# A change to a kernel

A Trainium2 kernel in raw Bass. Each change is traced through the code before it is run; then its result is given, and at the end why.

## The inputs

From the reference program:

~~~python
D_MODEL = 1024
BATCH = 1
SEQ = 1024
DEPTH = 1
GRID_W = 64
CTX_LEN = 256
CHUNK = 64
EPS = 1e-6
NEG_BIG = -1e30
ML_HEADS = 4
ML_QK = D_MODEL // 8
ML_V = D_MODEL // 4
GLA_HEADS = 4
GLA_QK = D_MODEL // 8
GLA_V = D_MODEL // 4
GLA_RANK = 16
GLA_TAU = 16.0
CONV_K = 3
N_GROUPS = 4
EXPERTS_PER_GROUP = 4
N_EXPERTS = N_GROUPS * EXPERTS_PER_GROUP
TOP_K = 2
D_EXPERT = D_MODEL // 2
MOE_BLOCK = 128
ML_QK_W = ML_HEADS * ML_QK
ML_V_W = ML_HEADS * ML_V
GLA_QK_W = GLA_HEADS * GLA_QK
GLA_V_W = GLA_HEADS * GLA_V
IN_SIZES = (ML_QK_W, ML_QK_W, ML_V_W, ML_V_W, 4 * ML_HEADS,
            GLA_QK_W, GLA_QK_W, GLA_V_W, GLA_V_W, 2 * GLA_RANK,
            D_MODEL, D_MODEL)
IN_WIDTH = sum(IN_SIZES)
kernel_name = 'hybrid_mlstm_gla_hmoe_dit'
_drawn_inputs = setup_inputs
def setup_inputs(seed: int = 0) -> dict:
    key = jax.random.key(seed)
    ks = jax.random.split(key, 26)
    def nrm(k, shape, scale):
        return jax.random.normal(k, shape, jnp.float32) * scale
    L = DEPTH
    d = D_MODEL
    inv = d ** -0.5
    gate_offset = jnp.array([0.0, 3.0], jnp.float32)[None, None, :, None]
    return {
        'x': nrm(ks[0], (BATCH, SEQ, d), 1.0),
        'c': nrm(ks[1], (BATCH, d), 1.0),
        'ctx': nrm(ks[2], (BATCH, CTX_LEN, d), 1.0),
        'c_ctx': nrm(ks[3], (d,), 1.0),
        'w_mod': nrm(ks[4], (L, d, 6 * d), 0.5 * inv),
        'b_mod': nrm(ks[5], (L, 6 * d), 0.01),
        'g_norm1': 1.0 + nrm(ks[6], (L, d), 0.1),
        'w_in': nrm(ks[7], (L, d, IN_WIDTH), inv),
        'ml_conv': nrm(ks[8], (L, CONV_K, CONV_K, 2 * ML_QK_W), 1.0 / CONV_K),
        'ml_conv_b': nrm(ks[9], (L, 2 * ML_QK_W), 0.01),
        'b_mgate': (nrm(ks[10], (L, 2, 2, ML_HEADS), 0.1) + gate_offset).reshape(L, 4 * ML_HEADS),
        'ml_norm': 1.0 + nrm(ks[11], (L, ML_V_W), 0.1),
        'gla_w2': nrm(ks[12], (L, 2, GLA_RANK, GLA_QK_W), GLA_RANK ** -0.5),
        'gla_b2': nrm(ks[13], (L, 2, GLA_QK_W), 0.01),
        'gla_norm': 1.0 + nrm(ks[14], (L, GLA_V_W), 0.1),
        'w_proj_m': nrm(ks[15], (L, ML_V_W, d), ML_V_W ** -0.5),
        'w_proj_g': nrm(ks[16], (L, GLA_V_W, d), GLA_V_W ** -0.5),
        'w_out': nrm(ks[17], (L, d, d), inv),
        'g_norm2': 1.0 + nrm(ks[18], (L, d), 0.1),
        'w_grp': nrm(ks[19], (L, d, N_GROUPS), inv),
        'b_grp': nrm(ks[20], (L, N_GROUPS), 0.01),
        'w_rexp': nrm(ks[21], (L, d, N_EXPERTS), inv),
        'b_rexp': nrm(ks[22], (L, N_EXPERTS), 0.01),
        'w_up': nrm(ks[23], (L, N_EXPERTS, d, 2 * D_EXPERT), inv),
        'w_down': nrm(ks[24], (L, N_EXPERTS, D_EXPERT, d), D_EXPERT ** -0.5),
        'g_final': 1.0 + nrm(ks[25], (d,), 0.1),
    }
def setup_inputs(seed=0):
    import zlib
    import numpy as np
    out = dict(_drawn_inputs(seed))
    spreads = {}
    factors = {'ctx': 4.483,
     'c_ctx': 6.714,
     'b_mod': 4.567,
     'ml_conv_b': 23.532,
     'ml_norm': 4.913,
     'gla_w2': 2.827,
     'gla_b2': 27.295,
     'gla_norm': 4.153,
     'b_grp': 36.402,
     'b_rexp': 33.886}
    for name, (base, spread) in spreads.items():
        noise = np.random.default_rng([zlib.crc32(name.encode()), seed]).standard_normal(out[name].shape)
        drawn = base * np.exp(spread * noise) if base else spread * noise
        out[name] = __import__('jax').numpy.asarray(drawn.astype(out[name].dtype))
    for name, factor in factors.items():
        out[name] = (out[name] * factor).astype(out[name].dtype)
    return out
~~~

## The kernel

This version passes the check below. Parts that the changes do not touch are left out, as marked.

~~~python
from contextlib import ExitStack
import concourse.bass as bass
from concourse import mybir
F32 = mybir.dt.float32
F32R = mybir.dt.float32r
I32 = mybir.dt.int32
ALU = mybir.AluOpType
ACT = mybir.ActivationFunctionType
AX = mybir.AxisListType
P = 128
D = 1024
KD = D // P
SEQ = 1024
CTX = 256
T = CTX + SEQ
NT = T // P
NC = CTX // P
NL = SEQ // P
GRID_W = 64
GRID_H = SEQ // GRID_W
HEADS = 4
DK = 128
DV = 256
# ... lines 24 to 33 left out
BLOCKS = (SEQ * TOP_K + EXPERTS * (P - 1)) // P
# ... lines 35 to 39 left out
COLS = 512
# ... lines 41 to 123 left out
def front(nc, m, sem, w):
    NB = 6 * D // COLS
    SLOTS = 3
    COLUMN_BLOCKS = 4
    with ExitStack() as ctx:
        sb = lambda n, s, dt=F32: ctx.enter_context(nc.sbuf_tensor(n, s, dt))
        wt = sb("fr_w", [P, SLOTS, KD, COLS])
# ... lines 131 to 140 left out
        st = sb("fr_stat", [P, NT, 3])
# ... lines 142 to 146 left out
        (c_loaded, c_ready, first_ready, masks_built, rows_done, row_ready, out_done, out_moved, a1_ready, stat,
         xn_ready, turned, scaled, split_hi, split_lo) = (
            sem(f"fr_{n}") for n in (
                "c_loaded", "c_ready", "first_ready", "masks_built", "rows_done", "row_ready", "out_done",
# ... lines 151 to 159 left out
        def _(sp):
            def load(n):
                if n >= SLOTS:
                    sp.wait_ge(rows_done, n - SLOTS + 1)
                sp.dma_start(wt[:, n % SLOTS, :, :], wsrc[:, :, n * COLS:(n + 1) * COLS])\
# ... lines 165 to 188 left out
        def _(act):
            def load_x(t):
                if t >= 2:
                    act.wait_ge(xn_ready, t - 1)
                src = w["ctx"][0, t * P:(t + 1) * P, :] if t < NC else w["x"][0, (t - NC) * P:(t - NC + 1) * P, :]
                act.dma_start(xt[:, t % 2, :], src).then_inc(x_loaded[t % 2], 16)
            def normalise(t):
                j = t % 2
                act.wait_ge(x_loaded[j], 16 * (t // 2) + 16)
                act.activation(junk[:, :], xt[:, j, :], ACT.Square, accum_out=st[:, t, 0:1]).then_inc(stat, 1)
                act.wait_ge(stat, 3 * t + 1)
                act.activation(st[:, t, 1:2], st[:, t, 0:1], ACT.Ln, bias=m.eps[:, 0:1], scale=1.0 / D)\
                    .then_inc(stat, 1)
                act.wait_ge(stat, 3 * t + 2)
                act.activation(st[:, t, 2:3], st[:, t, 1:2], ACT.Exp, scale=-0.5).then_inc(stat, 1)
# ... lines 204 to 206 left out
                act.activation(xn[:, j, :], xt[:, j, :], ACT.Copy, scale=st[:, t, 2:3]).then_inc(xn_ready, 1)
                if t + 2 < NT:
                    load_x(t + 2)
            def move(n):
                act.wait_ge(out_done, n + 1)
                if n < COLUMN_BLOCKS:
                    act.activation(m.mod_col[:, 4 * n:4 * n + 4, :],
                                   out_ps[n % 2][:, 0:8].rearrange("p (c s) -> p c s", s=2), ACT.Copy)\
                        .then_inc(out_moved, 1)
                else:
                    if n - COLUMN_BLOCKS >= 2:
                        act.wait_ge(spread_stored[n % 2], 16 * ((n - COLUMN_BLOCKS) // 2))
                    act.activation(spread[:, n % 2, :], out_ps[n % 2][:, :], ACT.Copy).then_inc(out_moved, 1)
# ... lines 220 to 224 left out
            act.activation(c_act[:, :, :], c_raw[:, :, :], ACT.Silu).then_inc(c_ready, 1)
# ... lines 226 to 234 left out
        def _(pool):
            pool.affine_select(out=first[:, :], in_=m.ones[0:2, :], compare_op=ALU.is_equal, fill=0.0,
# ... lines 237 to 245 left out
        def _(pe):
            def rows(n):
# ... lines 248 to 250 left out
                for k in range(KD):
                    last = pe.matmul(rows_ps[n % 2][:, :], c_act[:, :, k], wt[:, n % SLOTS, k, :],
# ... lines 253 to 274 left out
            pe.wait_ge(c_ready, 1)
# ... lines 276 to 282 left out
        def _(dve):
# ... lines 284 to 290 left out
            def leave(t):
                stream = 1 if t < NC else 0
# ... lines 293 to 313 left out
def project_qk(nc, m, sem, w):
    IW = GRID_W + 2
    with ExitStack() as ctx:
        sb = lambda n, s, dt=F32: ctx.enter_context(nc.sbuf_tensor(n, s, dt))
# ... lines 318 to 327 left out
        (cleared, bias_loaded, hi_done, lo_done, made, small_left, image, left_g, tap, conv, done, m_stored,
         g_stored) = (
            sem(f"qk_{n}") for n in (
                "cleared", "bias_loaded", "hi_done", "lo_done", "made", "small_left", "image", "left_g", "tap", "conv",
# ... lines 332 to 337 left out
        pair = lambda s: (s - 1) // 2
        is_k = lambda s: pair(s) >= HEADS
# ... lines 340 to 343 left out
        def _(sp):
            def load(s):
                j = s % 2
                if s == 0:
                    sp.wait_ge(cleared, 1)
# ... lines 349 to 354 left out
                col = pair(s) * P + (QG if is_g(s) else QM)
                sp.dma_start(raw[:, j, :, :], wsrc[:, :, col:col + P]).then_inc(w_loaded[j], 16)
            def store(s):
                h = pair(s) % HEADS
                if is_m(s):
                    sp.wait_ge(done, pair(s) + 1)
                    src, dst, arrived = acc, (m.km_d if is_k(s) else m.qm_d), m_stored
                else:
                    sp.wait_ge(left_g, pair(s) + 1)
# ... lines 364 to 369 left out
            sp.wait_ge(cleared, 2)
# ... lines 371 to 385 left out
        def _(pool):
            pool.memset(raw[:, 0, :, :], 0.0).then_inc(cleared, 1)
            pool.wait_ge(cleared, 1)
            pool.memset(bias[:, :], 0.0).then_inc(cleared, 1)
            pool.wait_ge(cleared, 2)
            pool.memset(img[:, :], 0.0).then_inc(cleared, 1)
            pool.memset(line[:, :], 0.0).then_inc(cleared, 1)
        @block.tensor
        def _(pe):
            for s in range(NTILES):
# ... lines 396 to 399 left out
                elif is_m(s - 2):
                    pe.wait_ge(image, pair(s - 2) + 1)
                elif is_g(s - 2):
                    pe.wait_ge(left_g, pair(s - 2) + 1)
# ... lines 404 to 412 left out
        def _(act):
            def weight_hi(s):
# ... lines 415 to 418 left out
                act.activation(w_hi[:, j, :, :], raw[:, j, :, :], ACT.Copy).then_inc(hi_done, 1)
            def leave(s):
# ... lines 421 to 428 left out
                elif is_m(s):
                    if s == 1:
                        act.wait_ge(cleared, 4)
                    else:
                        act.wait_ge(conv, pair(s))
                    v = img[:, :].rearrange("p (y x) -> p y x", x=IW)
                    ins = act.activation(v[:, 1:GRID_H + 1, 1:GRID_W + 1],
                                         ps[j][:, 0:SEQ].rearrange("p (y x) -> p y x", x=GRID_W), ACT.Copy)
                    if is_k(s):
                        ins = act.activation(line[:, 1:CTX + 1], ps[j][:, SEQ:SEQ + CTX], ACT.Copy)
                    ins.then_inc(image, 1)
                else:
                    if pair(s):
                        act.wait_ge(g_stored, 16 * pair(s))
                    scale = 1.0 if is_k(s) else float(DK) ** -0.5
                    ins = act.activation(plain[:, CTX:T], ps[j][:, 0:SEQ], ACT.Copy, scale=scale)
                    if is_k(s):
                        ins = act.activation(plain[:, 0:CTX], ps[j][:, SEQ:SEQ + CTX], ACT.Copy)
                    ins.then_inc(left_g, 1)
            def silu(s):
                n = pair(s)
# ... lines 450 to 464 left out
        def _(dve):
# ... lines 466 to 470 left out
            def convolve(s):
                n = pair(s)
# ... lines 473 to 505 left out
def project_rows(nc, m, sem, w):
    PS = 4
    PLAN = [(VM, m.vals[0]), (VG, m.vals[1])]
    with ExitStack() as ctx:
        sb = lambda n, s, dt=F32: ctx.enter_context(nc.sbuf_tensor(n, s, dt))
# ... lines 511 to 563 left out
        def _(act):
            for n in range(NT * NB):
# ... lines 566 to 568 left out
                act.activation(stage[:, n % PS, :], ps[n % PS][:, :], ACT.Copy).then_inc(moved, 1)
# ... lines 570 to 579 left out
def gate_rows(nc, m, sem, w):
    R = GATE_ROWS
    with ExitStack() as ctx:
        sb = lambda n, s: ctx.enter_context(nc.sbuf_tensor(n, s, F32))
# ... lines 584 to 591 left out
        dec = sb("gr_dec", [R, NT])
# ... lines 593 to 604 left out
        def _(sp):
            for dst, src in ((m.km, m.km_d), (m.qm, m.qm_d)):
# ... lines 607 to 618 left out
        def _(act):
# ... lines 620 to 626 left out
            then(act.activation(tmp[:, :], tmp[:, :], ACT.Exp, scale=-1.0))
            then(act.activation(tmp[:, :], tmp[:, :], ACT.Ln, bias=1.0))
            act.wait_ge(step, 13)
            then(act.activation(emt[:, :], mx[:, :], ACT.Exp, scale=-1.0))
# ... lines 631 to 633 left out
            then(act.activation(dec[:, :], dec[:, :], ACT.Exp))
        @block.vector
        def _(dve):
# ... lines 637 to 661 left out
            then(dve.tensor_copy(prev[BW, 0:NC - 1], mv[BW, 1:NC, 0]))
            then(dve.tensor_copy(prev[BW, NT - 1:NT], mv[BW, 0:1, 0]))
            then(dve.tensor_copy(prev[BW, NC:NT - 1], mv[BW, NC + 1:NT, 0]))
# ... lines 665 to 673 left out
            dve.tensor_tensor(dec[:, :], end[:, :], prev[:, :], ALU.add).then_inc(step, 1)
# ... lines 675 to 679 left out
            dve.tensor_copy(m.dec_all[:, :, :], decps[:, :, :]).then_inc(moved, 1)
            dve.wait_ge(moved, 9)
        @block.tensor
        def _(pe):
# ... lines 684 to 688 left out
            for r in range(2 * HEADS):
                last = pe.matmul(decps[:, r, :], m.row_of[:, r, :], dec[:, :], start=True, stop=True)
            last.then_inc(turned, 1)
STEPS = 2 * NT
FIRST_OUT = 2 * NC
OUTS = STEPS - FIRST_OUT
# ... lines 695 to 697 left out
def chunk_of(u):
    i = u // 2
    if u % 2 == 0:
        return i
    return NC - 1 - i if i < NC else NT - 1 + NC - i
def first_visit(u):
    return u // 2 < NC + NL // 2
def visit_of_other(u):
    i = NT - 1 + NC - u // 2
    return 2 * i + 1 - u % 2
class GateUnits:
    GATE_COLS = (OM, RG, MGM, MGG)
    def __init__(self, nc, m, ctx, sem, w, tag, half):
        sb = lambda n, s, dt=F32: ctx.enter_context(nc.sbuf_tensor(f"{tag}_{n}", s, dt))
# ... lines 712 to 719 left out
        (self.hi_done, self.lo_done, self.made, self.kept, self.left, self.plus, self.logged, self.gate,
         self.ready) = (
            sem(f"{tag}_u_{n}") for n in (
                "hi_done", "lo_done", "made", "kept", "left", "plus", "logged", "gate", "ready"))
# ... lines 724 to 731 left out
    def high(self, act, g):
# ... lines 733 to 737 left out
        act.activation(self.w_hi[:, g % 2, :, :], self.raw[:, g % 2, :, :], ACT.Copy).then_inc(self.hi_done, 1)
# ... lines 739 to 759 left out
    def take(self, act, g):
# ... lines 761 to 763 left out
        if self.is_silu(g):
            act.wait_ge(self.stored[g % 2], 16 * (g // 2))
            act.activation(self.out[:, g % 2, :], self.ps[:, :], ACT.Copy).then_inc(self.kept, 1)
        act.activation(self.e[:, g % 2, :], self.ps[:, :], ACT.Exp, scale=-1.0).then_inc(self.left, 1)
# ... lines 768 to 771 left out
    def finish(self, act, g):
# ... lines 773 to 778 left out
        if self.is_silu(g):
            act.activation(e, e, ACT.Exp, scale=-1.0).then_inc(self.gate, 1)
        else:
            if g >= 2:
                act.wait_ge(self.stored[g % 2], 16 * (g // 2))
            act.activation(out, e, ACT.Exp, scale=-1.0).then_inc(self.ready, 1)
    def scale(self, pool, g):
        if self.is_silu(g):
            out = self.out[:, g % 2, :]
            pool.wait_ge(self.kept, g % KD + 1)
# ... lines 789 to 791 left out
        sp.wait_ge(self.ready, g + 1)
        rows = slice(g % KD * P, (g % KD + 1) * P)
        sp.dma_start(self.m.gates[g // KD, rows, self.half * HALF:(self.half + 1) * HALF], self.out[:, g % 2, :])\
            .then_inc(self.stored[g % 2], 16)
    def all_stored(self, sp):
        for j in range(2):
            sp.wait_ge(self.stored[j], 16 * (UNITS // 2))
def mlstm_scan(nc, m, sem, w):
    SC = float(DK) ** -0.5
# ... lines 801 to 826 stand in the diff
        @block.sync
        def _(sp):
# ... lines 829 to 836 stand in the diff
                    sp.wait_ge(qi_ready, n - 1)
                src = m.scan_rows[d, c - NC:c - NC + 1].rearrange("c q h t -> c (q h t)")
                sp.dma_start(rows[:, d, :, :].rearrange("p q n -> p (q n)"), src.partition_broadcast(P))\
                    .then_inc(rows_loaded[d], 16)
            def store_h(u):
                d, c, n = u % 2, chunk_of(u), u - FIRST_OUT
                sp.wait_ge(h_left, n + 1)
                sp.dma_start(m.hm[(c - NC) * P:(c - NC + 1) * P, :], hm[:, d, :]).then_inc(h_stored[d], 16)
            units.load(sp, 0)
# ... lines 846 to 850 left out
            for u in range(STEPS):
# ... lines 852 to 857 left out
                if FIRST_OUT + 2 <= u + 2 < STEPS:
                    load_rows(u + 2)
                if u + 2 < STEPS:
                    load_v(u + 2)
                if n >= 1:
                    units.store(sp, 2 * n - 1)
                if n >= 0 and first_visit(u):
                    store_h(u)
            units.store(sp, UNITS - 2)
            units.store(sp, UNITS - 1)
            units.all_stored(sp)
            for d in range(2):
                sp.wait_ge(h_stored[d], 16 * FIRST_VISITS)
# ... lines 871 to 878 stand in the diff
                sign = 1 - 2 * d
                pool.affine_select(out=expo[:, d, :, :], in_=expo[:, d, :, :], compare_op=ALU.is_ge,
                                   fill=NEG_BIG, base=0, pattern=[[0, HEADS], [sign, P]],
                                   channel_multiplier=-sign).then_inc(masked, 1)
            def add_h(u):
                d, c, n = u % 2, chunk_of(u), u - FIRST_OUT
                pool.wait_ge(h_left, n + 1)
                pool.wait_ge(h_stored[1 - d], 16 * ((visit_of_other(u) - FIRST_OUT) // 2 + 1))
                pool.dma_start(m.hm[(c - NC) * P:(c - NC + 1) * P, :], hm[:, d, :], accum_op=ALU.add)\
# ... lines 888 to 890 left out
            for u in range(STEPS):
                n = u - FIRST_OUT
                if n >= 1:
                    units.plus_one(pool, 2 * n - 1)
                    units.scale(pool, 2 * n - 2)
                    units.low(pool, 2 * n + 1)
                if FIRST_OUT <= u + 1 < STEPS:
                    mask(u + 1)
                if n >= 0:
                    units.plus_one(pool, 2 * n)
                    if n >= 1:
                        units.scale(pool, 2 * n - 1)
# ... lines 903 to 907 left out
        def _(act):
            def leave(u):
                d, n = u % 2, u - FIRST_OUT
                act.wait_ge(den_ready, n + 1)
                if n >= 2:
                    before = n // 2
                    if before <= FIRST_VISITS:
                        act.wait_ge(h_stored[d], 16 * before)
                    else:
# ... lines 917 to 923 stand in the diff
            for u in range(FIRST_OUT, STEPS):
                d, n = u % 2, u - FIRST_OUT
                if n >= 1:
                    units.take(act, 2 * n - 1)
                    units.finish(act, 2 * n - 2)
                    units.high(act, 2 * n + 1)
                act.wait_ge(masked, n + 1)
                act.activation(expo[:, d, :, :], expo[:, d, :, :], ACT.Exp).then_inc(exp_ready, 1)
                units.take(act, 2 * n)
# ... lines 933 to 935 left out
                leave(u)
            units.take(act, UNITS - 1)
            units.finish(act, UNITS - 2)
            units.finish(act, UNITS - 1)
        @block.tensor
        def _(pe):
            def keys(u):
                if u:
                    pe.wait_ge(kw_ready, u)
# ... lines 945 to 1007 stand in the diff
                gcol = slice(32 * d, 32 * d + HEADS)
                return a[:, c, gcol].rearrange("p (h n) -> p h n", n=1).to_broadcast([P, HEADS, P])
            def weigh_keys(u):
                d = u % 2
                dve.wait_ge(keys_t, u + 1)
                dve.tensor_tensor(kw[:, d, :, :], heads(t_ps[:, :]), per_key(m.ws_col, chunk_of(u), d), ALU.mult)\
                    .then_inc(kw_ready, 1)
            def weigh_scores(u):
# ... lines 1016 to 1022 stand in the diff
                dve.wait_ge(rows_loaded[d], 16 * (n // 2) + 16)
                dve.tensor_tensor(expo[:, d, :, :], heads(rows[:, d, 0, :]), per_key(m.g_col, c, d), ALU.add)\
                    .then_inc(expo_ready, 1)
                dve.tensor_tensor(qi[:, d, :, :], m.qm[:, c - NC, :, :], heads(rows[:, d, 1, :]), ALU.mult)\
                    .then_inc(qi_ready, 1)
            def denominators(u):
                d, n = u % 2, u - FIRST_OUT
                dve.wait_ge(out_made, n + 1)
# ... lines 1031 to 1054 stand in the diff
                    weigh_keys(u)
                if n >= 0:
                    weigh_scores(u)
                if FIRST_OUT <= u + 1 < STEPS:
                    prepare(u + 1)
                if n >= 0:
                    denominators(u)
                if kept(u):
                    if u == 0:
                        dve.wait_ge(cleared, 2)
                    update(u)
def gla_scan(nc, m, sem, w):
    H = HEADS
# ... lines 1068 to 1071 left out
    with ExitStack() as ctx:
        sb = lambda n, s: ctx.enter_context(nc.sbuf_tensor(n, s, F32))
        bank = lambda n, k=1: ctx.enter_context(nc.psum_tensor(n, [P, k * 512], F32))
# ... lines 1075 to 1087 left out
        at = sb("gl_scores", [P, H * P])
# ... lines 1089 to 1091 left out
        z_ps = bank("gl_z_ps")
        lv_ps = [bank(f"gl_lv_ps{q}") for q in range(2)]
        o_ps, st_ps = bank("gl_o_ps", 2), bank("gl_st_ps", 2)
        units = GateUnits(nc, m, ctx, sem, w, "gl", 1)
        v_loaded, k_loaded, q_loaded, o_stored, o_added = ([sem(f"gl_{n}{d}") for d in range(2)] for n in (
            "v_loaded", "k_loaded", "q_loaded", "o_stored", "o_added"))
        q_exp = sem("gl_q_exp")
        half_loaded, w2_cleared, w2_loaded = sem("gl_half_loaded"), sem("gl_w2_cleared"), sem("gl_w2_loaded")
        (cleared, z_made, z_ready, z_abs, log_ready, la_ready, b_ready, ex_in, ex_ready, lv_in, lv_exp, qk_ready,
         qe_ready, ke_ready, dg_made, dg_left, lv_made, lv_left, turned, ket_ready, o_made, o_left, state_made,
         s_ready, decay_kept) = (
            sem(f"gl_{n}") for n in (
                "cleared", "z_made", "z_ready", "z_abs", "log_ready", "la_ready", "b_ready", "ex_in", "ex_ready",
                "lv_in", "lv_exp", "qk_ready", "qe_ready", "ke_ready", "dg_made", "dg_left", "lv_made", "lv_left",
                "turned", "ket_ready", "o_made", "o_left", "state_made", "s_ready", "decay_kept"))
        block = ctx.enter_context(nc.Block())
        heads = lambda ap: ap.rearrange("p (h n) -> p h n", h=H)
        kept = lambda u: u < STEPS - 2
# ... lines 1110 to 1129 left out
        def _(sp):
            def load_v(u):
                d, c, n = u % 2, chunk_of(u), u - FIRST_OUT
                if n >= 2:
                    sp.wait_ge(o_made, n - 1)
                if u >= 2:
                    sp.wait_ge(state_made, u - 1)
                sp.dma_start(v[:, d, :], m.vals[1, c * P:(c + 1) * P, :]).then_inc(v_loaded[d], 16)
            def load_kq(u):
                d, c, n = u % 2, chunk_of(u), u - FIRST_OUT
# ... lines 1140 to 1146 left out
                if n >= 0:
                    sp.dma_start(qc[:, d, :, :], m.qg_d[c - NC]).then_inc(q_loaded[d], 16)
            def store_o(u):
                d, c, n = u % 2, chunk_of(u), u - FIRST_OUT
                sp.wait_ge(o_left, n + 1)
                sp.dma_start(m.og[(c - NC) * P:(c - NC + 1) * P, :], og[:, d, :]).then_inc(o_stored[d], 16)
# ... lines 1153 to 1163 left out
            for u in range(STEPS):
# ... lines 1165 to 1173 left out
                if u + 2 < STEPS:
# ... lines 1175 to 1183 left out
        def _(pool):
            pool.memset(w2[:, :, :], 0.0).then_inc(w2_cleared, 1)
            pool.memset(smat[:, :, :], 0.0).then_inc(cleared, 1)
            pool.memset(kl[:, :, :, :], 0.0).then_inc(cleared, 1)
            def inter(u):
# ... lines 1189 to 1193 left out
                pool.tensor_tensor(qe[:, :, :], qc[:, d, :, :], heads(ex[:, Q_IN, :]), ALU.mult).then_inc(qe_ready, 1)
# ... lines 1195 to 1202 left out
            def add_o(u):
                d, c, n = u % 2, chunk_of(u), u - FIRST_OUT
                pool.wait_ge(o_left, n + 1)
                pool.wait_ge(o_stored[1 - d], 16 * ((visit_of_other(u) - FIRST_OUT) // 2 + 1))
                pool.dma_start(m.og[(c - NC) * P:(c - NC + 1) * P, :], og[:, d, :], accum_op=ALU.add)\
# ... lines 1208 to 1210 left out
            for u in range(STEPS):
# ... lines 1212 to 1214 left out
                if n >= 1:
                    units.plus_one(pool, 2 * n - 1)
                    units.scale(pool, 2 * n - 2)
# ... lines 1218 to 1220 left out
                if FIRST_OUT <= u + 1 < STEPS:
                    lower_levels(u + 1)
                if n >= 0:
                    units.plus_one(pool, 2 * n)
                    if n >= 1:
                        units.scale(pool, 2 * n - 1)
                    units.low(pool, 2 * n + 2)
            units.plus_one(pool, UNITS - 1)
            add_o(STEPS - 1)
        @block.scalar
        def _(act):
            def logs(u):
# ... lines 1233 to 1236 left out
                act.activation(l1p[:, d, :], l1p[:, d, :], ACT.Exp, scale=-1.0).then_inc(z_abs, 1)
                act.wait_ge(z_abs, 2 * u + 2)
                act.activation(l1p[:, d, :], l1p[:, d, :], ACT.Ln, bias=1.0).then_inc(log_ready, 1)
            def factors(u):
# ... lines 1241 to 1244 left out
                act.activation(ex[:, first:Q_IN, :], ex[:, first:Q_IN, :], ACT.Exp, scale=1.0 / TAU)\
                    .then_inc(ex_ready, 1)
                if kept(u):
                    if u >= 2:
                        act.wait_ge(s_ready, u - 1)
                    act.activation(decay[:, d, :], heads(b[:, d, :])[:, :, end:end + 1].rearrange("p h a -> p (h a)"),
                                   ACT.Exp, scale=1.0 / TAU).then_inc(decay_kept, 1)
                if n >= 0:
                    if n >= 1:
                        act.wait_ge(qe_ready, n)
                    act.activation(ex[:, Q_IN, :], b[:, d, :], ACT.Exp, scale=1.0 / TAU).then_inc(q_exp, 1)
                    act.wait_ge(lv_in, n + 1)
                    act.activation(ex[:, 0:FIRST, :], ex[:, 0:FIRST, :], ACT.Exp, scale=1.0 / TAU)\
                        .then_inc(lv_exp, 1)
            def keys_out(u):
                act.wait_ge(turned, u + 1)
                if u:
                    act.wait_ge(state_made, u)
                act.activation(ket[:, :, :], heads(z_ps[:, :]), ACT.Copy).then_inc(ket_ready, 1)
            def leave(u):
# ... lines 1265 to 1272 left out
                act.activation(og[:, d, :], o_ps[:, :], ACT.Copy).then_inc(o_left, 1)
# ... lines 1274 to 1278 left out
            for u in range(STEPS):
# ... lines 1280 to 1283 left out
                if kept(u):
# ... lines 1285 to 1288 left out
                if u + 1 < STEPS:
# ... lines 1290 to 1295 left out
                if u + 1 < STEPS:
                    factors(u + 1)
            units.take(act, UNITS - 1)
            leave(STEPS - 1)
# ... lines 1300 to 1302 left out
        def _(pe):
            def decays(u):
                d, c = u % 2, chunk_of(u)
                if u == 0:
                    pe.wait_ge(w2_loaded, 32)
                else:
                    pe.wait_ge(ket_ready, min(u, STEPS - 2))
# ... lines 1310 to 1320 left out
            def state_sum(u):
                d = u % 2
                pe.wait_ge(v_loaded[d], 16 * (u // 2) + 16)
# ... lines 1324 to 1326 left out
                for h in range(H):
                    last = pe.matmul(st_ps[:, h * DV:(h + 1) * DV], ket[:, h, :], v[:, d, h * DV:(h + 1) * DV],
                                     start=True, stop=True)
                last.then_inc(state_made, 1)
            def level(u, at_l):
# ... lines 1332 to 1335 left out
                elif n:
# ... lines 1337 to 1350 left out
            def outputs(u):
                d, n = u % 2, u - FIRST_OUT
                pe.wait_ge(v_loaded[d], 16 * (u // 2) + 16)
# ... lines 1354 to 1357 left out
                for h in range(H):
                    o = o_ps[:, h * DV:(h + 1) * DV]
                    pe.matmul(o, at[:, h * P:(h + 1) * P], v[:, d, h * DV:(h + 1) * DV], start=True, stop=False)
                    last = pe.matmul(o, qe[:, h, :], smat[:, d, h * DV:(h + 1) * DV], start=False, stop=True)
                last.then_inc(o_made, 1)
            decays(0)
            pe.wait_ge(cleared, 2)
            for u in range(STEPS):
                n = u - FIRST_OUT
                if kept(u):
# ... lines 1368 to 1371 left out
                else:
                    level(u, 0)
                    if u + 1 < STEPS:
# ... lines 1375 to 1383 left out
                    if kept(u):
# ... lines 1385 to 1392 left out
        def _(dve):
            def take_z(u):
                d = u % 2
                dve.wait_ge(z_made, u + 1)
                dve.tensor_tensor(heads(z[:, d, :]), heads(z_ps[:, :]),
# ... lines 1398 to 1408 left out
            def exponents(u):
# ... lines 1410 to 1416 left out
                dve.tensor_tensor(heads(ex[:, K_OUT, :]), heads(bd)[:, :, end:end + 1].to_broadcast([P, H, P]),
                                  heads(bd), ALU.subtract).then_inc(ex_in, 1)
            def key_factors(u):
# ... lines 1420 to 1424 left out
                dve.tensor_tensor(ke[:, :, :], kc[:, d, :, :], heads(ex[:, K_OUT, :]), ALU.mult).then_inc(ke_ready, 1)
            def level_factors(u, at_l):
# ... lines 1427 to 1432 left out
                elif at_l == EARLY:
# ... lines 1434 to 1436 left out
                e = parts(heads(ex[:, l, :]))
                dve.tensor_tensor(ql[:, l, :].rearrange("p (h j i) -> p h j i", h=H, i=hl),
                                  parts(qc[:, d, :, :])[:, q_half], e[:, q_half], ALU.mult)
                dve.tensor_tensor(parts(heads(kl[:, d, l, :]))[:, k_half], parts(kc[:, d, :, :])[:, k_half],
                                  e[:, k_half], ALU.mult).then_inc(qk_ready, 1)
            def take_diagonal(u):
# ... lines 1443 to 1446 left out
                dve.tensor_tensor(heads(at[:, :]), heads(o_ps[:, 0:H * P]),
# ... lines 1448 to 1460 left out
            def update(u):
                d, n = u % 2, u - FIRST_OUT
                dve.wait_ge(state_made, u + 1)
# ... lines 1464 to 1466 left out
                for h in range(H):
                    o = smat[:, d, h * DV:(h + 1) * DV]
                    last = dve.scalar_tensor_tensor(out=o, in0=o, scalar=decay[:, d, h:h + 1],
                                                    in1=st_ps[:, h * DV:(h + 1) * DV], op0=ALU.mult, op1=ALU.add)
# ... lines 1471 to 1474 left out
            dve.wait_ge(cleared, 2)
            key_factors(0)
            for u in range(STEPS):
# ... lines 1478 to 1481 left out
                if 1 <= u and kept(u - 1):
                    update(u - 1)
                if u + 1 < STEPS:
# ... lines 1485 to 1489 left out
                if u + 1 < STEPS:
# ... lines 1491 to 1495 left out
                if kept(u + 1):
# ... lines 1497 to 1500 left out
def mix_out(nc, m, sem, w):
    HF = SEQ // 2
    TH = NL // 2
    OG, ZX = 2, KD + 3
    with ExitStack() as ctx:
        sb = lambda n, s, dt=F32: ctx.enter_context(nc.sbuf_tensor(n, s, dt))
# ... lines 1507 to 1525 left out
        st = sb("mo_stat", [P, 4, 3, TH * HEADS])
# ... lines 1527 to 1555 left out
        def _(sp):
            def load_in(r):
# ... lines 1558 to 1560 left out
                for t in range(TH):
                    n = TH * hf + t
                    sp.dma_start(hin[:, t, :], (m.hm, m.og)[q][n * P:(n + 1) * P, :]).then_inc(in_loaded[t], 16)
# ... lines 1564 to 1645 left out
        def _(act):
            act.preload_act_table_set('natural_log_exp_and_others')
            def norms(r, pair):
                for t in (2 * pair, 2 * pair + 1):
                    act.wait_ge(in_loaded[t], 16 * r + 16)
                    for h in range(HEADS):
                        at = HEADS * t + h
                        last = act.activation(junk[:, (at % 8) * DV:(at % 8 + 1) * DV], hin[:, t, h * DV:(h + 1) * DV], ACT.Square,
                                              accum_out=st[:, r, 0, at:at + 1])
                last.then_inc(squares, 1)
                two = slice(2 * HEADS * pair, 2 * HEADS * (pair + 1))
                act.wait_ge(squares, 2 * (2 * r + pair) + 1)
                act.activation(st[:, r, 1, two], st[:, r, 0, two], ACT.Ln, bias=m.eps[:, 0:1], scale=1.0 / DV)\
                    .then_inc(squares, 1)
                act.wait_ge(squares, 2 * (2 * r + pair) + 2)
                act.activation(st[:, r, 2, two], st[:, r, 1, two], ACT.Exp, scale=-0.5).then_inc(rstd, 1)
            def weight_hi(u):
# ... lines 1663 to 1665 left out
                act.activation(w_hi[:, u % 2, :, :], w_raw[:, u % 2, :, :], ACT.Copy).then_inc(wh_done, 1)
            def branch_hi(g):
# ... lines 1668 to 1671 left out
                act.activation(br_hi[:, r % 2, g % KD, :], br[:, g % 2, :], ACT.Copy).then_inc(b_hi, 1)
            def leave(u):
                hf, q, b = where(u)
                if q == 1:
# ... lines 1676 to 1678 left out
                    act.activation(y_hi[:, b, :], zx[:, slot(hf, 0, b), :], ACT.Copy).then_inc(yh_done, 1)
                elif q == 2:
                    act.wait_ge(made, u + 1)
                    act.wait_ge(gt1_loaded, 16)
                    act.activation(zx[:, slot(hf, 2, b), :], ps[:, u % 3, :], ACT.Copy, scale=gt1[:, b:b + 1])\
                        .then_inc(x_left, 1)
            def tile_norm(i):
# ... lines 1686 to 1688 left out
                act.activation(st2[:, i, 1:2], st2[:, i, 0:1], ACT.Ln, bias=m.eps[:, 0:1], scale=1.0 / D)\
                    .then_inc(x_stat, 1)
                act.wait_ge(x_stat, 3 * i + 2)
                act.activation(st2[:, i, 2:3], st2[:, i, 1:2], ACT.Exp, scale=-0.5).then_inc(x_stat, 1)
            def tile_turned(i):
# ... lines 1694 to 1696 left out
                act.activation(h2t[:, :, :], ps[:, 3:5, :].rearrange("p a (k n) -> p (a k) n", n=P), ACT.Copy)\
# ... lines 1698 to 1737 left out
        def _(dve):
            def scale_in(r, pair):
                dve.wait_ge(rstd, 2 * r + pair + 1)
# ... lines 1741 to 1910 left out
def route(nc, m, sem, w):
# ... lines 1912 to 1914 left out
    WIDE = BLOCKS + 1
    with ExitStack() as ctx:
        sb = lambda n, s, dt=F32: ctx.enter_context(nc.sbuf_tensor(n, s, dt))
# ... lines 1918 to 1930 left out
        both = sb("rt_both", [P, N * E])
# ... lines 1932 to 1995 left out
        def _(act):
# ... lines 1997 to 2001 left out
            for q in range(2):
                act.wait_ge(first[q], 16)
                for at in (slice(0, PIECE // 2), slice(PIECE // 2, PIECE)):
                    act.activation(w_hi[:, q, at], raw[:, q, at], ACT.Copy).then_inc(m.hi_done[q], 1)
        @block.tensor
        def _(pe):
            pe.wait_ge(ranked, 1)
            pe.matmul(cum_ps[:, :], m.before[:, :], both[:, :], start=True, stop=True)
            pe.matmul(tot_ps[:, :], m.ones[:, :], both[:, :], start=True, stop=True).then_inc(built, 1)
# ... lines 2011 to 2125 left out
def experts(nc, m, sem, w):
    with ExitStack() as ctx:
        sb = lambda n, s, dt=F32: ctx.enter_context(nc.sbuf_tensor(n, s, dt))
        bank = lambda n, k=1: ctx.enter_context(nc.psum_tensor(n, [P, k * 512], F32))
# ... lines 2130 to 2252 left out
        def _(act):
            def split_hi(b, q):
# ... lines 2255 to 2257 left out
                for h in (slice(0, HALF), slice(HALF, PIECE)):
                    act.activation(hi[:, q, h], raw[:, q, h], ACT.Copy).then_inc(hi_done[q], 1)
            def x_hi(b):
                act.wait_ge(s["t_x"], b + 1)
                act.activation(xt_hi[:, :], x_ps[:, :], ACT.Copy).then_inc(s["x_hi"], 1)
# ... lines 2263 to 2318 left out
def combine(nc, m, sem, w):
    with ExitStack() as ctx:
        sb = lambda n, s: ctx.enter_context(nc.sbuf_tensor(n, s, F32))
# ... lines 2322 to 2325 left out
        st = sb("co_stat", [P, NL, 3])
# ... lines 2327 to 2346 left out
        def _(act):
            act.preload_act_table_set('natural_log_exp_and_others')
            for n in range(NL):
                act.wait_ge(x_loaded[n], 16)
                act.activation(junk[:, :], x[:, n, :], ACT.Square, accum_out=st[:, n, 0:1]).then_inc(squares, 1)
# ... lines 2352 to 2355 left out
                act.activation(st[:, n, 2:3], st[:, n, 1:2], ACT.Exp, scale=-0.5).then_inc(stat, 1)
# ... lines 2357 to 2363 left out
def build(nc, w, out, upto=99):
    m = Shared()
    top = ExitStack()
    with top:
# ... lines 2368 to 2376 left out
        def place(stack, name, shape, dt=F32, side="left"):
            return stack.enter_context(nc.sbuf_tensor(name, shape, dt, side=side))
# ... lines 2379 to 2384 left out
        m.vals = dram("vals", [2, T, D])
# ... lines 2386 to 2391 left out
        m.hm = dram("mlstm_out", [SEQ, D])
# ... lines 2393 to 2396 left out
        m.ones = place(top, "ones", [P, P])
        m.before = place(top, "before", [P, P])
# ... lines 2399 to 2471 left out
~~~

## The check

Each version is built for the chip and then run in the instruction-level simulator with its race detector on. The run must end, and the outputs must be finite and agree with the reference within bounds. A version can fail by a data race, a semaphore race, a deadlock, NaN or inf, wrong values, a read of memory that it has not written, or a refusal by the build. The simulator fills memory that was never written with NaN and refuses most reads of bytes that still belong to an earlier tile.

## Change 1, to the kernel above

~~~diff
--- before.py
+++ after.py
@@ -801,26 +801,29 @@
     with ExitStack() as ctx:
         sb = lambda n, s: ctx.enter_context(nc.sbuf_tensor(n, s, F32))
         bank = lambda n, k=1: ctx.enter_context(nc.psum_tensor(n, [P, k * 512], F32))
-        v = sb("ml_v", [P, 2, D])
+        WIDE = DV + 1
+        v = sb("ml_v", [P, 2, HEADS, WIDE])
         rows = sb("ml_rows", [P, 2, 2, HEADS * P])
         expo = sb("ml_expo", [P, 2, HEADS, P])
         wt = sb("ml_wt", [P, 2, HEADS, P])
         qi = sb("ml_qi", [P, 2, HEADS, P])
         kw = sb("ml_kw", [P, 2, HEADS, P])
         den = sb("ml_den", [P, 2, HEADS])
-        cmat = sb("ml_c", [P, 2, D])
-        nvec = sb("ml_n", [P, 2, HEADS])
+        cmat = sb("ml_c", [P, 2, HEADS, WIDE])
         hm = sb("ml_h", [P, 2, D])
-        s_ps, t_ps = bank("ml_s_ps"), bank("ml_t_ps")
-        num_ps, st_ps, small_ps = bank("ml_num_ps", 2), bank("ml_st_ps", 2), bank("ml_small_ps")
+        t_ps, num_ps, st_ps = bank("ml_t_ps"), bank("ml_num_ps", HEADS), bank("ml_st_ps", 2)
+        by_head = num_ps[:, :].rearrange("p (h n) -> p h n", h=HEADS)
+        num, den_ps, s_ps = by_head[:, :, 0:WIDE], by_head[:, :, DV:WIDE], by_head[:, :, 264:264 + P]
+        st = st_ps[:, :].rearrange("p (j n) -> p j n", j=2)[:, :, 0:WIDE]
+        state_of = lambda u, h: st[:, h % 2, :] if u >= FIRST_OUT else num[:, h, :]
         units = GateUnits(nc, m, ctx, sem, w, "ml", 0)
         v_loaded, rows_loaded, h_stored, h_added = ([sem(f"ml_{n}{d}") for d in range(2)] for n in (
             "v_loaded", "rows_loaded", "h_stored", "h_added"))
         (cleared, scores, keys_t, expo_ready, masked, exp_ready, w_ready, qi_ready, kw_ready, out_made, state_made,
-         c_ready, den_step, den_ready, h_left, n_step) = (
+         c_ready, den_step, den_ready, h_left) = (
             sem(f"ml_{n}") for n in (
                 "cleared", "scores", "keys_t", "expo_ready", "masked", "exp_ready", "w_ready", "qi_ready", "kw_ready",
-                "out_made", "state_made", "c_ready", "den_step", "den_ready", "h_left", "n_step"))
+                "out_made", "state_made", "c_ready", "den_step", "den_ready", "h_left"))
         block = ctx.enter_context(nc.Block())
         heads = lambda ap: ap.rearrange("p (h n) -> p h n", h=HEADS)
         kept = lambda u: u < STEPS - 2
@@ -829,8 +832,9 @@
             def load_v(u):
                 d, c = u % 2, chunk_of(u)
                 if u >= 2:
-                    sp.wait_ge(state_made, u - 1)
-                sp.dma_start(v[:, d, :], m.vals[0, c * P:(c + 1) * P, :]).then_inc(v_loaded[d], 16)
+                    sp.wait_ge(state_made, 2 * u - 2)
+                sp.dma_start(v[:, d, :, 0:DV], m.vals[0, c * P:(c + 1) * P, :].rearrange("p (h n) -> p h n", h=HEADS))\
+                    .then_inc(v_loaded[d], 16)
             def load_rows(u):
                 d, c, n = u % 2, chunk_of(u), u - FIRST_OUT
                 if n >= 2:
@@ -871,8 +875,8 @@
                 sp.wait_ge(h_added[d], 16 * (OUTS // 2 - FIRST_VISITS))
         @block.gpsimd
         def _(pool):
-            pool.memset(cmat[:, :, :], 0.0).then_inc(cleared, 1)
-            pool.memset(nvec[:, :, :], 0.0).then_inc(cleared, 1)
+            pool.memset(cmat[:, :, :, :], 0.0).then_inc(cleared, 1)
+            pool.memset(v[:, :, :, DV:WIDE], 1.0).then_inc(cleared, 1)
             def mask(u):
                 d, n = u % 2, u - FIRST_OUT
                 pool.wait_ge(expo_ready, n + 1)
@@ -917,7 +921,7 @@
                         act.wait_ge(h_added[d], 16 * (before - FIRST_VISITS))
                 for h in range(HEADS):
                     at = slice(h * DV, (h + 1) * DV)
-                    last = act.activation(hm[:, d, at], num_ps[:, at], ACT.Copy, scale=den[:, d, h:h + 1])
+                    last = act.activation(hm[:, d, at], num[:, h, 0:DV], ACT.Copy, scale=den[:, d, h:h + 1])
                 last.then_inc(h_left, 1)
             units.high(act, 0)
             units.high(act, 1)
@@ -945,63 +949,52 @@
                 for h in range(HEADS):
                     last = pe.transpose(t_ps[:, h * P:(h + 1) * P], m.km[:, chunk_of(u), h, :], m.ident[:, :])
                 last.then_inc(keys_t, 1)
-            def key_sums(u):
-                d = u % 2
-                pe.wait_ge(kw_ready, u + 1)
-                if u:
-                    pe.wait_ge(c_ready, u)
-                else:
-                    pe.wait_ge(cleared, 2)
-                for h in range(HEADS):
-                    pe.matmul(small_ps[:, 8 + h:9 + h], kw[:, d, h, :], m.ones[:, 0:1], start=True, stop=True)
             def outputs(u):
                 d, n = u % 2, u - FIRST_OUT
                 pe.wait_ge(v_loaded[d], 16 * (u // 2) + 16)
                 pe.wait_ge(w_ready, n + 1)
                 pe.wait_ge(qi_ready, n + 1)
-                pe.wait_ge(c_ready, u - 1)
-                if n:
-                    pe.wait_ge(den_ready, n)
+                pe.wait_ge(c_ready, 2 * (u - 1))
                 for h in range(HEADS):
-                    o = small_ps[:, h:h + 1]
-                    pe.matmul(o, wt[:, d, h, :], m.ones[:, 0:1], start=True, stop=False)
-                    pe.matmul(o, qi[:, d, h, :], nvec[:, d, h:h + 1], start=False, stop=True)
+                    pe.matmul(num[:, h, :], wt[:, d, h, :], v[:, d, h, :], start=True, stop=False)
+                    last = pe.matmul(num[:, h, :], qi[:, d, h, :], cmat[:, d, h, :], start=False, stop=True)
+                last.then_inc(out_made, 1)
+            def state(u, pair):
+                d = u % 2
+                pe.wait_ge(kw_ready, u + 1)
+                pe.wait_ge(v_loaded[d], 16 * (u // 2) + 16)
+                pe.wait_ge(cleared, 2)
+                if u >= FIRST_OUT:
+                    pe.wait_ge(c_ready, 2 * u + pair)
+                elif u:
+                    pe.wait_ge(c_ready, 2 * u)
+                for h in (2 * pair, 2 * pair + 1):
+                    last = pe.matmul(state_of(u, h), kw[:, d, h, :], v[:, d, h, :], start=True, stop=True)
+                last.then_inc(state_made, 1)
+            def products(u):
+                c, n = chunk_of(u), u - FIRST_OUT
                 if n:
                     pe.wait_ge(h_left, n)
+                else:
+                    pe.wait_ge(c_ready, 2 * u)
                 for h in range(HEADS):
-                    o = num_ps[:, h * DV:(h + 1) * DV]
-                    pe.matmul(o, wt[:, d, h, :], v[:, d, h * DV:(h + 1) * DV], start=True, stop=False)
-                    last = pe.matmul(o, qi[:, d, h, :], cmat[:, d, h * DV:(h + 1) * DV], start=False, stop=True)
-                last.then_inc(out_made, 1)
-            def state(u):
-                d = u % 2
-                pe.wait_ge(v_loaded[d], 16 * (u // 2) + 16)
-                for h in range(HEADS):
-                    last = pe.matmul(st_ps[:, h * DV:(h + 1) * DV], kw[:, d, h, :], v[:, d, h * DV:(h + 1) * DV],
-                                     start=True, stop=True)
-                last.then_inc(state_made, 1)
-            def products(u):
-                c = chunk_of(u)
-                for h in range(HEADS):
-                    last = pe.matmul(s_ps[:, h * P:(h + 1) * P], m.km[:, c, h, :], m.qm[:, c - NC, h, :],
-                                     start=True, stop=True)
+                    last = pe.matmul(s_ps[:, h, :], m.km[:, c, h, :], m.qm[:, c - NC, h, :], start=True, stop=True)
                 last.then_inc(scores, 1)
             for u in range(STEPS):
                 n = u - FIRST_OUT
+                if n >= 0:
+                    products(u)
                 if kept(u):
                     keys(u)
                 if n >= 0:
                     units.multiply(pe, 2 * n)
-                if kept(u):
-                    key_sums(u)
-                if n >= 0:
                     outputs(u)
                 if kept(u):
-                    state(u)
-                if FIRST_OUT <= u + 1 < STEPS:
-                    products(u + 1)
+                    state(u, 0)
                 if n >= 0:
                     units.multiply(pe, 2 * n + 1)
+                if kept(u):
+                    state(u, 1)
         @block.vector
         def _(dve):
             def per_key(a, c, d):
@@ -1016,7 +1009,7 @@
                 d, n = u % 2, u - FIRST_OUT
                 dve.wait_ge(exp_ready, n + 1)
                 dve.wait_ge(scores, n + 1)
-                dve.scalar_tensor_tensor(out=wt[:, d, :, :], in0=heads(s_ps[:, :]), scalar=SC, in1=expo[:, d, :, :],
+                dve.scalar_tensor_tensor(out=wt[:, d, :, :], in0=s_ps, scalar=SC, in1=expo[:, d, :, :],
                                          op0=ALU.mult, op1=ALU.mult).then_inc(w_ready, 1)
             def prepare(u):
                 d, n, c = u % 2, u - FIRST_OUT, chunk_of(u)
@@ -1031,24 +1024,24 @@
                 if n >= 2:
                     dve.wait_ge(h_left, n - 1)
                 dn = den[:, d, :]
-                dve.scalar_tensor_tensor(out=dn, in0=small_ps[:, 0:HEADS], scalar=-1.0,
+                total = den_ps.rearrange("p h a -> p (h a)")
+                dve.scalar_tensor_tensor(out=dn, in0=total, scalar=-1.0,
                                          in1=m.emt_col[:, chunk_of(u), 32 * d:32 * d + HEADS],
                                          op0=ALU.mult, op1=ALU.max).then_inc(den_step, 1)
                 dve.wait_ge(den_step, 2 * n + 1)
-                dve.tensor_tensor(dn, small_ps[:, 0:HEADS], dn, ALU.max).then_inc(den_step, 1)
+                dve.tensor_tensor(dn, total, dn, ALU.max).then_inc(den_step, 1)
                 dve.wait_ge(den_step, 2 * n + 2)
                 dve.reciprocal(dn, dn).then_inc(den_ready, 1)
             def update(u):
                 d, c = u % 2, chunk_of(u)
-                dve.wait_ge(state_made, u + 1)
-                dec = lambda h0, h1: m.dec_all[:, HEADS * d + h0:HEADS * d + h1, c:c + 1].rearrange("p h a -> p (h a)")
-                dve.tensor_tensor(nvec[:, d, :], nvec[:, d, :], dec(0, HEADS), ALU.mult).then_inc(n_step, 1)
-                for h in range(HEADS):
-                    o = cmat[:, d, h * DV:(h + 1) * DV]
-                    dve.scalar_tensor_tensor(out=o, in0=o, scalar=dec(h, h + 1), in1=st_ps[:, h * DV:(h + 1) * DV],
-                                             op0=ALU.mult, op1=ALU.add)
-                dve.wait_ge(n_step, u + 1)
-                dve.tensor_tensor(nvec[:, d, :], nvec[:, d, :], small_ps[:, 8:8 + HEADS], ALU.add).then_inc(c_ready, 1)
+                for pair in range(2):
+                    dve.wait_ge(state_made, 2 * u + pair + 1)
+                    for h in (2 * pair, 2 * pair + 1):
+                        o = cmat[:, d, h, :]
+                        dec = m.dec_all[:, HEADS * d + h, c:c + 1]
+                        last = dve.scalar_tensor_tensor(out=o, in0=o, scalar=dec, in1=state_of(u, h),
+                                                        op0=ALU.mult, op1=ALU.add)
+                    last.then_inc(c_ready, 1)
             for u in range(STEPS):
                 n = u - FIRST_OUT
                 if kept(u):
~~~

### Trace

1. The diff in order.
   - Allocation: `v` and `cmat` become [P, 2, 4, 257]. `nvec`, `s_ps`, `small_ps` and `n_step` go. `num_ps` grows to four banks, and the views `num`, `den_ps`, `s_ps`, `st` and `state_of` appear.
   - SP `load_v`: wait becomes `2 * u - 2`; the DMA fills columns 0:256 of each head.
   - Pool: the second memset puts 1.0 in column 256 of `v`.
   - ACT `leave`: reads `num[:, h, 0:DV]`.
   - PE: `key_sums` goes; `outputs`, `state(u, pair)` and `products` are rewritten, and the loop is reordered.
   - DVE: `weigh_scores`, `denominators` and `update` use the new views; `c_ready` counts two per step.

2. Space. PSUM before: s 1 + t 1 + num 2 + st 2 + small 1 = 7 banks. After: t 1 + num 4 + st 2 = 7. The bank in `GateUnits` is untouched. SBUF per partition: `v` +32 bytes, `cmat` +32, `nvec` −32, so 32 bytes more. In a `num` bank, columns 0..255 are numerators, 256 is the denominator, and 264..391 are scores, all under 512. A 257-column output stays in one bank, and 257 moving columns is below the limit of 512. Space closes.

3. Do the ones reach the right sums? Column 256 of `v` is 1.0, so `wt` times it is the old sum over `m.ones[:, 0:1]`. Column 256 of `cmat` starts at 0 and is updated as decay times itself plus the sum of `kw`: the old `nvec` recurrence. `qi` times that column is the old second matmul. The decay `m.dec_all[:, HEADS * d + h, c:c + 1]` is the same [P, 1] element as before. `total` merges h with a size-one axis, giving [P, 4] at step 512. The values agree.

4. Who writes column 256 before it is read? Pool's memset; the DMA never touches that column. The first reader is `state(0, 0)`, after `pe.wait_ge(cleared, 2)`, and two memsets make exactly 2. `outputs(4)` comes later on the same PE queue. The loads of `v` for u=0 and 1 are not ordered against this memset, but they write columns 0:256 while it writes 256: disjoint bytes. A detector using bounding boxes could object; nothing printed shows that it does.

5. Reuse of `v`. `load_v(2)` waits `state_made` 2, which is both pairs of u=0. `load_v(10)` waits 18, which is u=0..8 complete. `load_v(19)` waits 36, all of u=0..17. `outputs(u-2)` also reads `v`, but stands before `state(u-2, 1)` on PE. The Trainium skill says in "TensorE: Matmul & The Clock Gate" that matmuls start and end in program order, so the count covers it.

6. Early steps, u=0..3. The state goes to `num` banks 0..3. u=0 needs no `c_ready`; u=1 waits 2 and u=3 waits 6, with `2 * u` meaning that all updates of u-1 are done. Within one step pair 1 writes banks 2 and 3 while DVE may read banks 0 and 1: different banks. At u=4, `products(4)` enters the same banks after `c_ready` 8, which is update 3's second increment. No overlap.

7. Steps with output, for example u=10, n=6. `products(10)` waits `h_left` 6, so `leave(9)` has read every numerator. `leave(9)` itself waited `den_ready` 6, set by the reciprocal after both denominator reads, so DVE has left these banks. DVE reads scores after `scores` 7. `outputs(10)` writes the bank only after `w_ready` 7, the completion of that read. Then `out_made`, the denominators, `den_ready` and `leave(10)` follow one another. Can ACT and DVE be in one `num` bank together? `weigh_scores(11)` needs `products(11)`, which needs `h_left` 7. That closes.

8. Bits: "PSUM — Partial Sum Buffer" in the Trainium skill says that a first matmul clears the bits of its whole bank, not the data. `products` is a single-shot group whose scores were read before `outputs` begins. In `outputs` each head finishes its start/stop pair in its own bank before the next head. No open group is disturbed.

9. The two-bank ping, u>=4. `state(u, 0)` writes `st` 0 and 1 after `c_ready` 2u, so update(u-1) has read them. `state(u, 1)` writes the same two after 2u+1, so update(u) pair 0 has read them. Last: u=17 waits 34, then 35. DVE waits `state_made` 2u+1 and 2u+2. Could PE wait at pair 1 for a DVE that waits on PE? Before pair 0, DVE passes `weigh_scores(u)`, `prepare(u+1)` and `denominators(u)`. These wait directly on PE only for `keys`, `products`, `outputs` and `state(u, 0)`, all earlier on PE.

10. The RAW on `cmat`. `outputs(u)` waits `2 * (u - 1)`: at u=4 that is 6, updates 0..2, including the same direction's u=2; at u=19 it is 36, the total. `update(u)` overwrites after `state_made`, which follows `outputs(u)` on PE. Is DVE's own write of u-2 ordered before its read at u? `state(u, 0)` waited for `c_ready` 2u, so the wait on `state_made` carries that completion back to DVE.

11. The other buffers. `qi[d]` and `wt[d]` are rewritten after `denominators(u-2)` waited `out_made`. `kw[d]` is rewritten after update(u-2) saw both pairs. `t_ps` is still held by `kw_ready`. The removed `den_ready` wait in `outputs` is replaced by `h_left` in `products`.

12. Deadlock through the new order. `load_v(u+2)` now also waits for `multiply(2n+1)`, which stands before `state(u, 1)`. That product needs its weights; SP's printed lines after `load_v` hold only `units.store(sp, 2 * n - 1)` and `store_h`, so the load is not behind it in the iteration. ACT issues `take(2n-1)`, `high(2n+1)` and `take(2n)` before `leave(u)`; Pool issues `low(2n+1)` early. `products(u)` waits `leave(u-1)`, behind ACT's work of step u-1, whose `finish` needs earlier products and, where `is_silu` does not hold, an earlier store. Where `is_silu` holds, `take(2n-1)` needs `store(2n-3)`, issued in SP step n-1 after `load_v(u+1)`; that load waits `state(u-1, 1)`, which needs no unit later than 2n-1. The bodies of `load`, `multiply` and `low` are left out; the printed order yields no cycle.

13. Legality. Each DVE instruction has one PSUM tensor input: scores with `expo`, `total` with `emt_col` or `dn`, state with `cmat`. All start at partition 0. Pool touches SBUF only. The DMA's two sides are both [128, 4, 256]. Each semaphore whose count doubled keeps one incrementing engine.

14. Weighing. No fault was found. The riskiest new access is scores sharing the four `num` banks with numerators and denominators; `pe.wait_ge(h_left, n)` in `products`, with `w_ready` in `outputs`, closes it. What remains is the omitted unit code and the unordered but disjoint writes to `v`. The forecast is a pass.

Verdict before the run: it passes the check (chance of passing: 87 in 100).

### Result

The version passed the check. It also gave the right result on a Trainium2 chip.

## Why change 1 passed

A near version failed with a data race:

~~~text
PsumBankConflict: PSUM bank conflict (core 0): DVE READ(ml_num_ps) and the earlier PE WRITE(ml_num_ps) both use PSUM bank 1, partitions 0-31, and nothing orders them: the earlier instruction is PE instruction #2319 and engine DVE is only synchronized with PE instructions through #2316.
Prior Instruction I-4886 :  PE Matmult out=[dt.float32@ml_num_ps_set+264:[[2048, 128], [1, 128]]] in=[dt.float32@qm_set:[[4096, 128], [1, 128]], dt.float32@km_set+1024:[[5120, 128], [1, 128]]] start_tensor_calc=True stop_tensor_calc=True tile_size=(128, 128) tile_position=(0, 0) 
[cut]
~~~

From that version to this one:

~~~diff
--- before.py
+++ after.py
@@ -955,7 +955,5 @@
                 pe.wait_ge(w_ready, n + 1)
                 pe.wait_ge(qi_ready, n + 1)
-                pe.wait_ge(c_ready, 2 * (u - 1) if n else 2 * u)
-                if n:
-                    pe.wait_ge(h_left, n)
+                pe.wait_ge(c_ready, 2 * (u - 1))
                 for h in range(HEADS):
                     pe.matmul(num[:, h, :], wt[:, d, h, :], v[:, d, h, :], start=True, stop=False)
@@ -975,5 +973,9 @@
                 last.then_inc(state_made, 1)
             def products(u):
-                c = chunk_of(u)
+                c, n = chunk_of(u), u - FIRST_OUT
+                if n:
+                    pe.wait_ge(h_left, n)
+                else:
+                    pe.wait_ge(c_ready, 2 * u)
                 for h in range(HEADS):
                     last = pe.matmul(s_ps[:, h, :], m.km[:, c, h, :], m.qm[:, c - NC, h, :], start=True, stop=True)
@@ -981,20 +983,17 @@
             for u in range(STEPS):
                 n = u - FIRST_OUT
+                if n >= 0:
+                    products(u)
                 if kept(u):
                     keys(u)
                 if n >= 0:
                     units.multiply(pe, 2 * n)
-                if n >= 0:
                     outputs(u)
                 if kept(u):
                     state(u, 0)
-                if FIRST_OUT <= u + 1 < STEPS and u >= FIRST_OUT:
-                    products(u + 1)
+                if n >= 0:
+                    units.multiply(pe, 2 * n + 1)
                 if kept(u):
                     state(u, 1)
-                if u + 1 == FIRST_OUT:
-                    products(u + 1)
-                if n >= 0:
-                    units.multiply(pe, 2 * n + 1)
         @block.vector
         def _(dve):
~~~

The weak point is that scores (from column 264), numerators and denominators, and the early states from `state_of`, now share the four `num` banks. PE must not enter a bank that DVE or ACT may still be reading.

The near version broke this at the hand-over. The message's matmul reads `qm_set` at 0 and `km_set+1024`, which is 2 × 512, so chunk 2, head 0. It follows DVE's synchronisation point by three PE instructions (#2316 to #2319). That fits `products(4)` behind the two matmuls of `state(3, 1)`. The other visit of chunk 2, u=19, has no such matmuls in front.

The DVE read is therefore very likely `update(3)` pair 0 reading `num[:, 0, :]`; the message does not name it further. There `products(4)` waited for nothing, and the `2 * u` wait stood later, in `outputs`.

In this version `products(4)` itself runs `pe.wait_ge(c_ready, 2 * u)`, 8, the last increment of update 3. For later u, `pe.wait_ge(h_left, n)` does the same job: `leave` follows `den_ready`, so both readers are finished. A run lacking only that second wait: not run.

The deciding rule, that engines may not use one bank and quadrant together, is in the message and in the Trainium skill's PSUM page.

The trace in hindsight. The forecast was right. Step 6 decided it: `products(4)` "enters the same banks after `c_ready` 8", and four updates with two increments each make 8. That is the very wait whose lack in `products` the near version shows. Step 7 closes the steps after it through `h_left`, the line that step 14 names as closing the access it ranked riskiest; the near message points to the first hand-over instead. The pass settles step 4's doubt about the disjoint writes to `v` for this checker, and step 12's doubt about a cycle, which rested on the left-out bodies of `load`, `multiply` and `low`.

To carry over. When a change puts several results into one PSUM bank, check that the first matmul entering it, not a later one, waits for the last reader of each earlier result, including at the step where the bank's use changes.
